# A change to a kernel

A Trainium2 kernel in raw Bass. Each change is traced through the code before it is run; then its result is given, and at the end why.

## The inputs

From the reference program:

~~~python
D_MODEL = 1024
BATCH = 1
SEQ = 512
DEPTH = 1
EPS = 1e-6
N_MOD = 6
CONV_WIDTH = D_MODEL
CONV_KERNEL = 31
MLSTM_HEADS = 4
MLSTM_HEAD_DIM = D_MODEL // MLSTM_HEADS
MLSTM_WIDTH = MLSTM_HEADS * MLSTM_HEAD_DIM
QK_CONV = 4
CHUNK = 64
D_FF = ((8 * D_MODEL + 3 * 256 - 1) // (3 * 256)) * 256
N_GLU = 2 * CONV_WIDTH
N_QK = 2 * MLSTM_WIDTH
N_V = MLSTM_WIDTH
N_O = MLSTM_WIDTH
N_IF = 2 * MLSTM_HEADS
N_MERGE = 2 * D_MODEL
N_IN = N_GLU + N_QK + N_V + N_O + N_IF + N_MERGE
IN_SPLITS = (N_GLU, N_GLU + N_QK, N_GLU + N_QK + N_V, N_GLU + N_QK + N_V + N_O,
             N_GLU + N_QK + N_V + N_O + N_IF)
F_BIAS_OFFSET = N_GLU + N_QK + N_V + N_O + MLSTM_HEADS
DEPTH_2 = 2
N_MIXERS = 3
BLOCK = 128
ROPE_THETA = 500000.0
ROPE_FRAC = 4
NEG_INF = -1e30
A_HEADS = 8
A_QK_DIM = 128
A_ROPE_DIM = A_QK_DIM // ROPE_FRAC
A_NOPE_DIM = A_QK_DIM - A_ROPE_DIM
A_V_DIM = 128
A_KV_RANK = 256
IDX_HEADS = 16
IDX_DIM = 64
TOPK_MAX = 256
B_HEADS = 16
B_KV_HEADS = 4
B_WINDOW = 128
def setup_inputs(seed=0):
    out = dict(first_inputs(seed))
    for name, value in second_inputs(seed + 1).items():
        if name != "x":
            out[name + "_2"] = value
    return out
def setup_inputs(seed=0):
    import zlib
    import numpy as np
    out = dict(_drawn_inputs(seed))
    spreads = {}
    factors = {'conv_dw_b': 5.385,
     'conv_ln_b': 8.0,
     'b_conv_pw': 5.262,
     'qk_conv_b': 8.0,
     'mlstm_norm_g': 3.018,
     'g_mem_2': 8.0,
     'g_final_2': 8.7,
     'a_kv_norm_2': 8.0,
     'b_sinks_2': 30.759,
     'f_conv_b_2': 17.639,
     'g_ffn_2': 8.0}
    for name, (base, spread) in spreads.items():
        noise = np.random.default_rng([zlib.crc32(name.encode()), seed]).standard_normal(out[name].shape)
        drawn = base * np.exp(spread * noise) if base else spread * noise
        out[name] = __import__('jax').numpy.asarray(drawn.astype(out[name].dtype))
    for name, factor in factors.items():
        out[name] = (out[name] * factor).astype(out[name].dtype)
    return out
~~~

## The kernel

This version passes the check below. Parts that the changes do not touch are left out, as marked.

~~~python
from contextlib import ExitStack
import concourse.bass as bass
import concourse.mybir as mybir
import numpy as np
F32 = mybir.dt.float32
F32R = mybir.dt.float32r
I32 = mybir.dt.int32
ACT = mybir.ActivationFunctionType
ALU = mybir.AluOpType
AX = mybir.AxisListType.X
P = 128
T = 512
TB = T // P
D = 1024
DT = D // P
# ... lines 16 to 48 left out
    first, loaded, split, before, n, count = {}, {}, [], [], 0, [0, 0]
    for name, jobs in STAGES:
        first[name] = n
# ... lines 52 to 58 left out
FIRST, LOADED, JOB_SPLIT, SPLITS_BEFORE = job_table()
# ... lines 60 to 138 left out
class Steps:
    def __init__(self, eng, sem):
        self.eng, self.sem, self.base, self.n = eng, sem, 0, 0
    def did(self, ins):
        ins.then_inc(self.sem, 1)
        self.n += 1
    def settle(self, but=0):
        if not isinstance(self.base, int) or self.n > but:
            self.eng.wait_ge(self.sem, self.base + self.n - but)
# ... lines 148 to 153 left out
def build(nc, io):
    ctx = ExitStack()
    with ctx:
# ... lines 157 to 206 left out
        v_bias = trig[:, 2:4, :].rearrange("p a b -> p (a b)")
# ... lines 208 to 225 left out
        w_split = [split_region(f"w_split{p}", 2, DT * 2 * P) for p in range(2)]
# ... lines 227 to 237 left out
        RING = 4
# ... lines 239 to 266 left out
        banks = [ctx.enter_context(nc.psum_tensor(f"bank{i}", [P, T], F32)) for i in range(8)]
        weights_in = [sem("weights_in0"), sem("weights_in1")]
# ... lines 269 to 271 left out
        hi_ready = [sem("hi_ready0"), sem("hi_ready1")]
        lo_ready = [sem("lo_ready0"), sem("lo_ready1")]
        product_done = [sem("product_done0"), sem("product_done1")]
        bank_free = [sem("bank_free0"), sem("bank_free1")]
        act_steps, dve_steps, pool_steps = sem("act_steps"), sem("dve_steps"), sem("pool_steps")
        S = {n: sem(n) for n in (
            "start_ready mix_square0 mix_square1 rows_inverse rows_spread half_upper half_lower rows_ready "
            "mem_square mem_ready x_in ada_rows_done ada_rows_copied ada_first_done ada_begun ada_summed ada_copied ada_cols_done "
            "gates_zero gate_cum gate_ready cols_in cons_in consts_in pos_in vbias_in vbias_sums mem_in out_written pads_zero silu_c_ready modg_ready angle_ready "
            "square_ready square_used root_ready norm_ready norm_scaled norm_hi hid_hi_ready hid_ready sig_ready qk_raw conv4_begun conv4_ready conv_begun conv_taken "
            "softplus_ready g_turned decay_ready g_cols_ready nm_ready em_ready "
# ... lines 283 to 299 left out
        def slot(p, kc, n):
            return wslots[:, p * SLOT:p * SLOT + kc * n].rearrange("p (c n) -> p c n", n=n)
        JOBS = dict(STAGES)
        SIZE = {name: (OUT_K * P if name in ("a_out", "b_out") else DT * 2 * P) for name in SPLIT}
# ... lines 304 to 306 left out
        def pairs(eng, name, first=0, end=None):
# ... lines 308 to 316 left out
        def one(name, j):
            n = FIRST[name] + j
            return n % 2, n // 2
# ... lines 320 to 358 left out
        def norm_split(act, name, shift=None, first=0, end=DT):
            for c in range(first, end):
                n = SPLIT_TILES_BEFORE[name] + c
                act.wait_ge(S["norm_scaled"], n + 1)
# ... lines 363 to 395 left out
        def late_dve(dve, steps, norm, name, gate=None):
# ... lines 397 to 414 left out
            for j in range(DT):
# ... lines 416 to 418 left out
                dve.wait_ge(product_done[p], use + 1)
# ... lines 420 to 429 left out
                nc.vector.scalar_tensor_tensor(out=h_split[1][:, j, :], in0=bank, scalar=late_gain(norm, j), in1=h_split[0][:, j, :].bitcast(F32),
                                               op0=ALU.mult, op1=ALU.subtract).then_inc(S["late_ready"], 1)
# ... lines 432 to 453 left out
        def norm_dve(dve, steps, name, src, dst, gain, shift=None):
# ... lines 455 to 471 left out
        def norm_dve_split(dve, steps, name, src, gain, shift=None):
# ... lines 473 to 476 left out
            def scaled(c):
                if c >= 2:
                    dve.wait_ge(S["norm_ready"], TILES_BEFORE[name] + c - 1)
                nc.vector.scalar_tensor_tensor(out=banks[6 + c % 2][:], in0=src[:, c, :], scalar=gain(c), in1=root(name)[:],
                                               op0=ALU.mult, op1=ALU.mult).then_inc(S["norm_scaled"], 1)
            def lower(c):
                n = SPLIT_TILES_BEFORE[name] + c
                dve.wait_ge(S["norm_scaled"], n + 1)
# ... lines 485 to 544 left out
        def _(sp):
            w_in = io["w_in"].rearrange("(c p) n -> p c n", p=P)
            sp.dma_start(cols[:], io["columns"]).then_inc(S["cols_in"], 16)
            sp.dma_start(cons[:, 0:EARLY_CONSTS], io["constants"][:, 0:EARLY_CONSTS]).then_inc(S["cons_in"], 16)
            def fetch(name, kc, width, pieces, i, u, p):
                for lo, hi, src in pieces:
                    sp.dma_start(slot(p, kc, width)[:, :, lo:hi], src[:, :, 2 * i + u, :]).then_inc(weights_in[p], 16)
            def load(name, kc, width, pieces, also=None):
# ... lines 553 to 561 left out
                for i, u, p, use in pairs(sp, name, first):
                    if split:
                        sp.wait_ge(lo_ready[p], SPLITS_BEFORE[n0 + u] + i)
                    else:
                        sp.wait_ge(product_done[p], use)
# ... lines 567 to 569 left out
            def slot_free(n):
                p = n % 2
                before = slot_before(n)
                if JOB_SPLIT[before]:
                    sp.wait_ge(lo_ready[p], SPLITS_BEFORE[n])
                else:
                    sp.wait_ge(product_done[p], before // 2 + 1)
            def cut(w, lo, hi, n):
                return w[:, :, lo:hi].rearrange("p c (j n) -> p c j n", n=n)
            def load_one(name, j, kc, width, pieces):
                p, use = one(name, j)
                slot_free(FIRST[name] + j)
                for lo, hi, src in pieces:
                    sp.dma_start(slot(p, kc, width)[:, :, lo:hi], src).then_inc(weights_in[p], 16)
# ... lines 584 to 590 left out
            def load_glu(j):
# ... lines 592 to 594 left out
                sp.dma_start(slot(p, 1, DT * 2 * P)[:, 0, :], io["w_glu"][j]).then_inc(weights_in[p], 16)
            for half in range(2):
                sp.dma_start(xT[:, 4 * half:4 * half + 4, :].rearrange("p a b -> p (a b)"),
                             io["x"][:, 4 * T * half:4 * T * (half + 1)]).then_inc(x_first_in[half], 16)
            for c in range(DT):
                sp.dma_start(ada_first[c], io["w_ada_first"][c]).then_inc(ada_first_in[c], 16)
# ... lines 601 to 603 left out
            sp.dma_start(cons[:, EARLY_CONSTS:], io["constants"][:, EARLY_CONSTS:]).then_inc(S["consts_in"], 16)
# ... lines 605 to 616 left out
            sp.dma_start(memT, io["mem"].rearrange("(c p) t -> p c t", p=P)).then_inc(S["mem_in"], 16)
            sp.wait_ge(S["num_ready"], HEADS)
            sp.dma_start(pos_int, io["positions"]).then_inc(S["pos_in"], 16)
            load("conv_pw", DT, 2 * P, [(0, 2 * P, cut(io["w_conv_pw"][0].rearrange("(c p) n -> p c n", p=P), 0, D, 2 * P))])
            load("mix_out", DT, 2 * P, [(0, 2 * P, cut(io["w_out"][0].rearrange("(c p) n -> p c n", p=P), 0, D, 2 * P))])
            def load_mem(k):
# ... lines 623 to 626 left out
                sp.dma_start(mem_weights[k], io["w_mem_kv_2"][k].rearrange("(c p) n -> p c n", p=P)).then_inc(S["mem_weights_in"], 16)
# ... lines 628 to 645 left out
            for c in range(2):
                sp.dma_start(slot(p, 2, D).rearrange("p c (h n) -> p c h n", n=P)[:, c, :, 32:P], uk[:, c]).then_inc(weights_in[p], 16)
# ... lines 648 to 658 left out
            for c in range(LAST_POOL, DT):
                sp.wait_ge(S["norm_ready"], TILES_BEFORE["last"] + c - LAST_POOL + 1)
                sp.dma_start(io["out"].rearrange("(c p) t -> p c t", p=P)[:, c, :], xT[:, c, :]).then_inc(S["out_written"], 16)
            sp.wait_ge(S["out_written"], 16 * DT)
        @block.tensor
        def _(pe):
            def job(p, kc, width, rhs, tiles):
# ... lines 666 to 670 left out
                last.then_inc(product_done[p], 1)
            def product(name, kc, width, rhs, tiles=2, norm=None):
                def turn(i, u, p, use):
                    pe.wait_ge(weights_in[p], weights_of(name, u, i))
# ... lines 675 to 697 left out
            def split_job(p, kc, width, rhs, waits, tiles=2, split=None, between=(), late=None):
# ... lines 699 to 712 left out
                last.then_inc(product_done[p], 1)
            def split_product(name, kc, width, rhs, waits, tiles=2, also=None, norm=None, split=None):
                def turn(i, u, p, use):
                    pe.wait_ge(lo_ready[p], SPLITS_BEFORE[FIRST[name] + u] + i + 1)
# ... lines 717 to 721 left out
            def late_product(name, norm, late=True):
                for i, u, p, use in turn_of(name, 0):
                    pe.wait_ge(lo_ready[p], SPLITS_BEFORE[FIRST[name] + u] + 1)
                    pe.wait_ge(bank_free[p], use + 1)
                    split_job(p, DT, 2 * P, h_parts, ("late_ready", LATE_TILES[norm]) if u == 0 else None, late=norm if late and u == 0 else None)
                for i, u, p, use in pairs(pe, name, 1):
                    pe.wait_ge(lo_ready[p], SPLITS_BEFORE[FIRST[name] + u] + i + 1)
                    pe.wait_ge(bank_free[p], use + 1)
                    split_job(p, DT, 2 * P, h_parts, None)
            def start_split(name, j):
                p, use = one(name, j)
                pe.wait_ge(lo_ready[p], SPLITS_BEFORE[FIRST[name] + j] + 1)
                pe.wait_ge(bank_free[p], use + 1)
                return p
            def start_one(name, j):
                p, use = one(name, j)
                pe.wait_ge(weights_in[p], LOADED[FIRST[name] + j])
                pe.wait_ge(bank_free[p], use + 1)
                return p
            def product_one(name, j, kc, sizes, rhs, width=T):
                p = start_one(name, j)
                w = slot(p, kc, sum(sizes))
# ... lines 744 to 748 left out
                last.then_inc(product_done[p], 1)
            h_parts = lambda c, part: h_split[part][:, c, :]
# ... lines 751 to 775 left out
            def shift_scale(c):
# ... lines 777 to 786 left out
                last.then_inc(S["ada_rows_done"], 1)
            def to_columns(c):
                pe.wait_ge(S["ada_rows_copied"], c + 1)
                if c:
                    pe.wait_ge(S["norm_scaled"], c)
# ... lines 792 to 795 left out
            def start_next(name, j):
                p, use = one(name, j)
                pe.wait_ge(lo_ready[p], SPLITS_BEFORE[FIRST[name] + j] + 1)
# ... lines 799 to 804 left out
                    last = nc.tensor.matmul(banks[7][:, at:at + 1], ada_sums[:, m * P:(m + 1) * P], con("one", 1), start=True, stop=True)
                last.then_inc(S["ada_cols_done"], 1)
            p, use = one("glu", 0)
            w = [w_split[p][:, part, :].rearrange("p (c n) -> p c n", n=2 * P) for part in range(2)]
            def first_part(c, m):
                if (c, m) == (0, 0):
                    pe.wait_ge(S["half_lower"], 1)
                    pe.wait_ge(bank_free[p], use + 1)
                if (c, m) == (DT // 2, 0):
                    pe.wait_ge(lo_ready[p], SPLITS_BEFORE[FIRST["glu"]] + 1)
                if m == 0:
                    pe.wait_ge(S["norm_ready"], c + 1)
                for wp, hp in ((0, 0), (0, 1), (1, 0)):
                    last = nc.tensor.matmul(banks[2 * p + m][:], w[wp][:, c, m * P:(m + 1) * P], h_parts(c, hp),
# ... lines 819 to 824 stand in the diff
                if c < 2:
                    keep_clock(2, P)
                if c == 0:
                    pe.wait_ge(S["pads_zero"], 1)
# ... lines 829 to 854 stand in the diff
                    modulation((j - 3) // 2)
            for j in range(8):
                split_job(start_next("qk", j), DT, 2 * P, h_parts, None)
                if j % 2:
                    modulation((j + 5) // 2)
            split_job(start_next("gates", 0), DT, P, h_parts, None, tiles=1)
            for j in range(4):
# ... lines 862 to 864 left out
                else:
                    pe.wait_ge(S["half_lower"], 3)
                    pe.wait_ge(bank_free[p], use + 1)
                w = [w_split[p][:, part, :].rearrange("p (c n) -> p c n", n=2 * P) for part in range(2)]
                for b in range(TB):
                    for c in range(DT):
                        if (j, b, c) == (0, 0, DT // 2):
                            pe.wait_ge(lo_ready[p], SPLITS_BEFORE[FIRST["v"]] + 1)
                        for hp, wp in ((0, 0), (0, 1), (1, 0)):
                            last = nc.tensor.matmul(banks[2 * p + b // 2][:, (b % 2) * 2 * P:(b % 2 + 1) * 2 * P],
                                                    h_split[hp][:, c, b * P:(b + 1) * P], w[wp][:, c, :],
                                                    start=(c == 0 and wp + hp == 0), stop=(c == DT - 1 and hp == 1))
                last.then_inc(product_done[p], 1)
# ... lines 878 to 887 left out
            def tile_product(k, between=None):
                name, j, m = ("o", "merge_mlstm")[k // 8], k % 8 // 2, k % 2
                p, use = one(name, j)
                if m == 0:
                    pe.wait_ge(lo_ready[p], SPLITS_BEFORE[FIRST[name] + j] + 1)
                if k >= 2:
                    pe.wait_ge(S["tile_free"], k - 1)
                w = [w_split[p][:, part, :].rearrange("p (c n) -> p c n", n=2 * P) for part in range(2)]
                for c in range(DT):
                    for wp, hp in ((0, 0), (0, 1), (1, 0)):
                        last = nc.tensor.matmul(banks[m][:], w[wp][:, c, m * P:(m + 1) * P], h_parts(c, hp),
                                                start=(c == 0 and wp + hp == 0), stop=(c == DT - 1 and wp == 1))
                    if between and c == between[0]:
                        between[1]()
                last.then_inc(product_done[p] if m else S["tile_done"], 1)
# ... lines 903 to 928 left out
                        nc.tensor.matmul(banks[6][32 * q:32 * q + 32, 0:P], con("one", 32), probs_t[:, j, q * P:(q + 1) * P],
                                         start=(j == 0), stop=(j == q))
# ... lines 931 to 990 left out
            def memory_kv(name, k, between=None):
                pe.wait_ge(S["mem_weights_in"], 16 * (k + 1))
                pe.wait_ge(S["mem_ready"], DT)
                for j in range(2):
# ... lines 995 to 1004 left out
                    last.then_inc(product_done[p], 1)
# ... lines 1006 to 1067 left out
            def heads_part(name, j, k):
                p, use = one(name, j)
                before = GROUPS_BEFORE[k] // TB
                pe.wait_ge(lo_ready[p], SPLITS_BEFORE[FIRST[name] + j] + 1)
                pe.wait_ge(bank_free[p], use + 1)
                w = [w_split_out[p][:, part, :].rearrange("p (c n) -> p c n", n=P) for part in range(2)]
                for c in range(OUT_K):
# ... lines 1075 to 1078 left out
                    if c == OUT_K - 1:
                        last.then_inc(product_done[p], 1)
                    yield c
            def output(name, k, fill):
# ... lines 1083 to 1094 left out
                for i, u, p, use in pairs(pe, name, 1):
                    pe.wait_ge(lo_ready[p], SPLITS_BEFORE[FIRST[name] + u] + i + 1)
# ... lines 1097 to 1145 left out
            for i in range(2 * DT * 3):
                m, c = divmod(i // 3, DT)
                wp, hp = ((0, 0), (0, 1), (1, 0))[i % 3]
                last = nc.tensor.matmul(banks[2 * p + m][:], w[wp][:, c, m * P:(m + 1) * P], h_parts(c, hp),
                                        start=(c == 0 and wp + hp == 0), stop=(c == DT - 1 and wp == 1))
                if i == 2 * DT * 3 - 1:
                    last.then_inc(product_done[p], 1)
# ... lines 1153 to 1164 left out
            for hd in range(A_HEADS):
# ... lines 1166 to 1169 left out
                for c in range(2):
                    last = nc.tensor.matmul(k_bank(hd)[:], slot(p, 2, D)[:, c, hd * P:(hd + 1) * P], kv_low[:, c, :], start=(c == 0), stop=(c == 1))
                last.then_inc(S["k_made"] if hd < A_HEADS - 1 else product_done[p], 1)
# ... lines 1173 to 1175 left out
            for n in range(2 * TB):
# ... lines 1177 to 1181 left out
                for c in range(2):
                    last = nc.tensor.matmul(banks[6 + n % 2][:], kv_low[:, c, b * P:(b + 1) * P],
                                            slot(p, 2, D)[:, c, half * T:(half + 1) * T], start=(c == 0), stop=(c == 1))
                last.then_inc(S["v_made"] if n < 2 * TB - 1 else product_done[p], 1)
# ... lines 1186 to 1196 left out
                last = nc.tensor.matmul(banks[4][:, b:b + 1], rstd[0:1, b * P:(b + 1) * P], con("one", 1, 1), start=True, stop=True)
            last.then_inc(S["late_cols"], 1)
            split_job(start_split("b_k", 0), DT, 2 * P, h_parts, None)
# ... lines 1200 to 1210 left out
            w = [w_split[p][:, part, :].rearrange("p (c n) -> p c n", n=2 * P) for part in range(2)]
            for b in range(TB):
                for c in range(DT):
                    for hp, wp in ((0, 0), (0, 1), (1, 0)):
                        last = nc.tensor.matmul(banks[2 * p + b // 2][:, (b % 2) * 2 * P:(b % 2 + 1) * 2 * P],
                                                h_split[hp][:, c, b * P:(b + 1) * P], w[wp][:, c, :],
                                                start=(c == 0 and wp + hp == 0), stop=(c == DT - 1 and hp == 1))
                    if c % 4 == 3 and b * 2 + c // 4 < 7:
                        partners.pop(0)()
            last.then_inc(product_done[p], 1)
            p = start_split("b_qmem", 0)
            mem_part = [w_split[p][:, part, :].rearrange("p (c n) -> p c n", n=2 * P) for part in range(2)]
            between = partners + dups
            def mem_queries(k):
                m, c = divmod(k, DT)
                for wp, hp in ((0, 0), (0, 1), (1, 0)):
                    last = nc.tensor.matmul(banks[2 * p + m][:], mem_part[wp][:, c, m * P:(m + 1) * P], h_parts(c, hp),
                                            start=(c == 0 and wp + hp == 0), stop=(c == DT - 1 and wp == 1))
                if k == 2 * DT - 1:
                    last.then_inc(product_done[p], 1)
# ... lines 1231 to 1244 left out
                    nc.tensor.matmul(banks[7][:], con("one"), trig[:, 0, :], start=True, stop=True)
# ... lines 1246 to 1261 left out
        def _(act):
# ... lines 1263 to 1270 left out
            nc.scalar.activation(small[:, 112:113], con("eps", 1), ACT.Sqrt)
            for c in range(0, DT, 2):
                if c % 4 == 0:
                    act.wait_ge(x_first_in[c // 4], 16)
                if c >= 2:
                    act.wait_ge(S["square_used"], c - 1)
# ... lines 1277 to 1283 stand in the diff
                if n >= 2:
                    act.wait_ge(product_done[p], slot_before(n) // 2 + 1)
                nc.scalar.activation(split_of(JOB_STAGE[n], p)[:, 0, 0:size], slot(p, 1, size)[:, 0, :], ACT.Copy).then_inc(hi_ready[p], 1)
            def split_first(name, u):
                split_job(FIRST[name] + u)
            def split_after(name, j, take):
                n = slot_after(FIRST[name] + j)
# ... lines 1291 to 1293 left out
            def split_ahead(name, take=None, last_first=False):
                turns = JOBS[name] // 2
                for i, u, p, use in pairs(act, name, 0, turns - 1):
                    if name in SPLIT:
                        size = SIZE[name]
                        act.wait_ge(weights_in[p], weights_of(name, u, i + 1))
                        act.wait_ge(product_done[p], use + 1)
                        nc.scalar.activation(split_of(name, p)[:, 0, 0:size], slot(p, 1, size)[:, 0, :], ACT.Copy).then_inc(hi_ready[p], 1)
# ... lines 1302 to 1323 left out
            w_ada = io["w_ada"].rearrange("(c p) n -> p c n", p=P)
            def load_ada(k):
                act.dma_start(ada_ring[k % 2], w_ada[:, :, k * T:(k + 1) * T]).then_inc(ada_in[k % 2], 16)
            def take_rows(c):
                act.wait_ge(S["ada_rows_done"], c + 1)
                if c >= 2:
                    act.wait_ge(S["ada_first_done"], c - 1)
# ... lines 1331 to 1340 stand in the diff
                p, use = one(name, j)
                act.wait_ge(weights_in[p], LOADED[n])
                if n >= 2:
# ... lines 1344 to 1350 stand in the diff
            for hd in range(HEADS):
                nc.scalar.activation(ada_sums[:, 0:2 * P], v_bias[:, hd * 2 * P:(hd + 1) * 2 * P], ACT.Copy,
                                     scale=-1.0 / (2 * P), accum_out=small[:, 80 + hd:81 + hd]).then_inc(S["vbias_sums"], 1)
                act.wait_ge(S["vbias_sums"], hd + 1)
            def begin_ada(k):
                act.wait_ge(ada_in[k % 2], 16 * (k // 2 + 1))
                if k:
# ... lines 1358 to 1369 left out
            def begin_conv(pair):
                for c in (2 * pair, 2 * pair + 1):
                    p, use = one("glu", c)
# ... lines 1373 to 1383 left out
            def started(name, j):
# ... lines 1385 to 1389 left out
                else:
                    act.wait_ge(product_done[p], use + 1)
# ... lines 1392 to 1394 left out
            for j in range(8):
                p = started("glu", j)
# ... lines 1397 to 1403 left out
            for j in range(8):
                if j < 7:
                    p = started("qk", j)
                else:
                    p, use = one("qk", j)
                    act.wait_ge(product_done[p], use + 1)
# ... lines 1410 to 1417 left out
                if j == 7:
                    split_halves("v", 0)
# ... lines 1420 to 1436 left out
            steps.settle()
            steps.did(nc.scalar.activation(soft, soft, ACT.Exp, scale=-1.0))
            steps.settle()
            nc.scalar.activation(soft, soft, ACT.Ln, bias=1.0).then_inc(S["softplus_ready"], 1)
            for j in range(4):
                if j < 3:
                    p = started("v", j)
                else:
                    p, use = one("v", j)
                    act.wait_ge(product_done[p], use + 1)
# ... lines 1447 to 1458 left out
            def take_tile(k):
                name, j, m = ("o", "merge_mlstm")[k // 8], k % 8 // 2, k % 2
                if m:
                    p, use = one(name, j)
                    act.wait_ge(product_done[p], use + 1)
# ... lines 1464 to 1549 left out
            act.dma_start(xT[:].rearrange("p a b -> p (a b)"), io["x"]).then_inc(S["x_in"], 16)
# ... lines 1551 to 1554 left out
            def ffn(k):
                for half, (t0, tiles) in enumerate(HALVES):
                    def take(i, u, p, use):
                        n = FT * k + t0 + 2 * i + u
                        act.wait_ge(product_done[p], use + 1)
# ... lines 1560 to 1573 left out
                if k == 2:
# ... lines 1575 to 1581 left out
                    for c in range(LAST_POOL):
                        act.wait_ge(S["pool_tiles"], DT + A_HEADS + c + 1)
                        act.dma_start(io["out"].rearrange("(c p) t -> p c t", p=P)[:, c, :], xT[:, c, :]).then_inc(S["out_written"], 16)
# ... lines 1585 to 1601 left out
            def out_of_job(name, j, parts):
                p, use = one(name, j)
                act.wait_ge(product_done[p], use + 1)
# ... lines 1605 to 1613 left out
            def take_tiles(dst):
                def take(i, u, p, use):
                    act.wait_ge(product_done[p], use + 1)
# ... lines 1617 to 1620 left out
            def attend(k, output):
                g0, groups = GROUPS_BEFORE[k], ATTENTION[k] + ATTENTION[k + 1]
                def exps(g):
# ... lines 1624 to 1630 left out
                    for e, (lo, w) in enumerate(heads):
                        part = probs[:, n % RING, lo:lo + w + with_sink]
# ... lines 1633 to 1684 left out
            for hd in range(A_HEADS):
                if hd < A_HEADS - 1:
                    act.wait_ge(S["k_made"], hd + 1)
                else:
                    act.wait_ge(product_done[p], use + 1)
# ... lines 1690 to 1692 left out
            for n in range(2 * TB):
# ... lines 1694 to 1696 left out
                else:
                    act.wait_ge(product_done[p], use + 1)
# ... lines 1699 to 1714 left out
            act.wait_ge(product_done[p], use + 1)
# ... lines 1716 to 1727 left out
        def _(dve):
# ... lines 1729 to 1739 left out
            steps.settle()
# ... lines 1741 to 1753 left out
            def first_lower(c):
                dve.wait_ge(S["norm_hi"], c + 1)
                dve.wait_ge(S["norm_scaled"], c + 1)
                nc.vector.scalar_tensor_tensor(out=h_split[1][:, c, :], in0=banks[6 + c % 2][:], scalar=mod[:, c:c + 1],
                                               in1=h_split[0][:, c, :].bitcast(F32), op0=ALU.add, op1=ALU.subtract).then_inc(S["norm_ready"], 1)
            for c in range(DT):
                dve.wait_ge(S["ada_first_done"], c + 1)
                steps.settle()
                steps.did(nc.vector.tensor_tensor(mod[:, c:c + 1], banks[2][:, 2 * c:2 * c + 1], col("b_ada", c), ALU.add))
                steps.did(nc.vector.scalar_tensor_tensor(out=modg[:, 0, c:c + 1], in0=banks[2][:, 2 * c + 1:2 * c + 2], scalar=scale_bias[:, c:c + 1],
                                                         in1=col("norm_mix_g", c), op0=ALU.add, op1=ALU.mult))
                steps.settle()
                if c == 0:
                    dve.wait_ge(S["rows_spread"], 1)
                if c >= 2:
# ... lines 1769 to 1777 stand in the diff
                for c in range(first, end):
                    if c > 1:
                        steps.settle()
                    ins = nc.vector.scalar_tensor_tensor(out=banks[6][:], in0=ada_ring[k % 2][:, c, :], scalar=silu_c[:, c:c + 1],
                                                         in1=banks[6][:], op0=ALU.mult, op1=ALU.add)
                    if c < DT - 1:
# ... lines 1784 to 1788 left out
            def conv_taps(first, end):
                for s in range(first, end):
# ... lines 1791 to 1795 left out
                    else:
                        steps.settle(1 if s > first and r < PAIR - 1 else 0)
# ... lines 1798 to 1809 left out
            for hd in range(HEADS):
                part = v_bias[:, hd * 2 * P:(hd + 1) * 2 * P]
                steps.did(nc.vector.tensor_scalar(part, part, vb[:, hd:hd + 1], None, ALU.add))
            for j in range(8):
                p, use = one("glu", j)
# ... lines 1815 to 1819 left out
            for j in range(8):
                p, use = one("qk", j)
                for k in range(QW - 1):
                    for m in range(2):
# ... lines 1824 to 1826 left out
                        else:
                            steps.settle(0 if (k, m) == (QW - 2, 1) else 1)
# ... lines 1829 to 1837 left out
            def gate_rows():
# ... lines 1839 to 1842 left out
                steps.settle()
# ... lines 1844 to 1847 left out
                steps.settle()
                steps.did(nc.vector.tensor_tensor(logf, logf, soft, ALU.subtract))
                steps.settle()
                nc.vector.tensor_tensor_scan(cum_f, ones_row, logf, 0.0, ALU.mult, ALU.add).then_inc(S["gate_cum"], 1)
                dve.wait_ge(S["gate_cum"], 1)
                nc.vector.tensor_tensor(g_row, g_row, cum_f, ALU.subtract).then_inc(S["gate_ready"], 1)
                dve.wait_ge(S["gate_ready"], 1)
                steps.did(nc.vector.tensor_tensor_scan(neg_m, g_row, g_row, 0.0, ALU.max, ALU.max))
                steps.settle()
                steps.did(nc.vector.scalar_tensor_tensor(out=em_row, in0=cum_f, scalar=-1.0, in1=neg_m, op0=ALU.mult, op1=ALU.subtract))
                steps.settle()
                nc.vector.tensor_scalar(em_row, em_row, LARGEST_LOG, None, ALU.min).then_inc(S["nm_ready"], 1)
                nc.vector.tensor_scalar(neg_m, neg_m, -1.0, None, ALU.mult).then_inc(S["nm_ready"], 1)
            for j in range(4):
                p, use = one("v", j)
                means = small[:, 64 + TB * j:64 + TB * (j + 1)]
                for b in range(TB):
                    dve.wait_ge(S["v_sums_ready"], TB * j + TB // 2 * (b // 2 + 1))
                    last = nc.vector.scalar_tensor_tensor(out=v_tok[:, b, j * 2 * P:(j + 1) * 2 * P],
                                                          in0=banks[2 * p + b // 2][:, (b % 2) * 2 * P:(b % 2 + 1) * 2 * P], scalar=means[:, b:b + 1],
                                                          in1=v_bias[:, j * 2 * P:(j + 1) * 2 * P], op0=ALU.add, op1=ALU.add)
# ... lines 1869 to 1942 left out
            for c in range(DT):
                nc.vector.tensor_tensor(conv(c), conv(c), banks[4][:], ALU.subtract).then_inc(S["ln_dev"], 1)
# ... lines 1945 to 1951 left out
            for c in range(DT):
                dve.wait_ge(S["conv_hi_ready"], c + 1)
                nc.vector.tensor_tensor(conv_split[1][:, c, :], conv(c), conv_split[0][:, c, :].bitcast(F32),
                                        ALU.subtract).then_inc(S["conv_lo_ready"], 1)
# ... lines 1956 to 1975 left out
            for j in range(4):
                p, use = one("conv_pw", j)
                dve.wait_ge(product_done[p], use + 1)
# ... lines 1979 to 1987 left out
                for m in range(2):
                    out, t = banks[2 * p + m][:], 2 * j + m
                    dve.wait_ge(S["mixed_hi_ready"], t + 1)
                    nc.vector.tensor_tensor(mixed_split[1][:, t, :], out, mixed_split[0][:, t, :].bitcast(F32),
                                            ALU.subtract).then_inc(S["mixed_lo_ready"], 1)
# ... lines 1993 to 2003 left out
            def residual(name, tiles, gate=None, norm=None):
                def turn(i, u, p, use):
                    dve.wait_ge(product_done[p], use + 1)
# ... lines 2007 to 2042 left out
            def hidden(n, t, tiles, p, use):
# ... lines 2044 to 2046 left out
                nc.vector.tensor_tensor(hid[1][:, 0:tiles, :][:, t, :], banks[2 * p][:], hid[0][:, 0:tiles, :][:, t, :].bitcast(F32),
                                        ALU.subtract).then_inc(S["hid_ready"], 1)
# ... lines 2049 to 2065 left out
            def scaled_job(name, j, parts):
                p, use = one(name, j)
                dve.wait_ge(product_done[p], use + 1)
# ... lines 2069 to 2094 left out
            def attend(k, early=None):
# ... lines 2096 to 2123 left out
                def weights(g):
                    n = g0 + g
                    steps.settle()
                    for e, (lo, w) in enumerate(groups[g]["heads"]):
                        part = probs[:, n % RING, lo:lo + w]
                        last = nc.vector.tensor_scalar(part, part, stat(n, e), None, ALU.mult)
                    last.then_inc(S["at_probs"], 1)
                def lower(g):
# ... lines 2132 to 2134 left out
                    nc.vector.tensor_tensor(out, unit_bank(n // TB)[:], upper.bitcast(F32), ALU.subtract).then_inc(S["at_low"], 1)
# ... lines 2136 to 2148 left out
            def ffn(k):
                for half, (t0, tiles) in enumerate(HALVES):
                    w3, _ = conv3_of(k, t0, tiles)
                    for i, u, p, use in pairs(dve, f"ffn{k}_up{half}"):
# ... lines 2153 to 2156 left out
                        dve.wait_ge(product_done[p], use + 1)
# ... lines 2158 to 2211 left out
            for b in range(1, TB):
# ... lines 2213 to 2215 left out
                steps.settle()
                steps.did(nc.vector.tensor_tensor(diagonal, diagonal, con("after_fill"), ALU.add))
                for k in range(TOPK // 8):
# ... lines 2219 to 2221 left out
                    steps.settle()
                    steps.did(nc.vector.max(small[:, 96:104], left))
                    steps.settle()
                    steps.did(nc.vector.match_replace(left, small[:, 96:104], left, CHOSEN))
                steps.settle()
                steps.did(nc.vector.tensor_scalar(left, left, CHOSEN, None, ALU.is_equal))
                steps.settle()
                steps.did(nc.vector.tensor_scalar(left, left, -1.0, -NEG, ALU.add, ALU.mult))
            steps.settle()
# ... lines 2231 to 2250 left out
        def _(pool):
            steps = Steps(pool, pool_steps)
            def lower_weights(name, p, before, pieces=1):
                size, part = SIZE[name], split_of(name, p)
                pool.wait_ge(hi_ready[p], before + 1)
                for k in range(pieces):
                    cols_of = slice(k * size // pieces, (k + 1) * size // pieces)
                    last = nc.gpsimd.tensor_tensor(part[:, 1, cols_of], slot(p, 1, size)[:, 0, cols_of], part[:, 0, cols_of].bitcast(F32),
                                                   ALU.subtract)
                last.then_inc(lo_ready[p], 1)
            def split_weights(*names, first=0):
                for name in names:
                    if first == "turn":
                        for i, u, p, use in turn_of(name, 0):
                            lower_weights(name, p, SPLITS_BEFORE[FIRST[name] + u])
                    elif JOBS[name] > 2:
                        for i, u, p, use in pairs(pool, name, first):
                            lower_weights(name, p, SPLITS_BEFORE[FIRST[name] + u] + i)
                    else:
                        for n in range(FIRST[name], FIRST[name] + JOBS[name]):
                            lower_weights(name, n % 2, SPLITS_BEFORE[n])
            def ffn(k):
                split_weights(*(name for name, _ in ffn_stages(k)))
            def lower_job(name, j, pieces=1):
                n = FIRST[name] + j
                lower_weights(name, n % 2, SPLITS_BEFORE[n], pieces)
            def lower_halves(name, j, nth):
                p, size = one(name, j)[0], SIZE[name]
                pool.wait_ge(S["half_upper"], nth)
                half = size // 2
                raw = slot(p, 1, size)[:, 0, :]
                nc.gpsimd.tensor_tensor(w_split[p][:, 1, 0:half], raw[:, 0:half], w_split[p][:, 0, 0:half].bitcast(F32),
                                        ALU.subtract).then_inc(S["half_lower"], 1)
                pool.wait_ge(hi_ready[p], SPLITS_BEFORE[FIRST[name] + j] + 1)
                nc.gpsimd.tensor_tensor(w_split[p][:, 1, half:size], raw[:, half:size], w_split[p][:, 0, half:size].bitcast(F32),
                                        ALU.subtract).then_inc(lo_ready[p], 1)
            steps.did(nc.gpsimd.memset(quarter[:], 0.0))
            steps.settle()
            for q in range(4):
                last = nc.gpsimd.memset(quarter[32 * q:32 * q + 1, q * P:(q + 1) * P], 1.0)
                if q < 3:
                    steps.did(last)
# ... lines 2293 to 2310 stand in the diff
                lower_job("glu", j)
            for j in range(7):
                lower_job("qk", j)
            p, use = one("gates", 0)
            pool.wait_ge(lo_ready[p], SPLITS_BEFORE[FIRST["gates"]])
# ... lines 2316 to 2322 stand in the diff
                lower_job("o", j)
            def gated(hd):
                for t in (2 * hd, 2 * hd + 1):
                    pool.wait_ge(S["hm_ready"], t + 1)
                    nc.gpsimd.tensor_tensor(qk[:, t, QW - 1:], qk[:, t, QW - 1:], o_gate[:, t, :], ALU.mult).then_inc(S["pool_tiles"], 1)
            for j in range(4):
                lower_job("merge_mlstm", j)
# ... lines 2330 to 2371 left out
            pool.wait_ge(lo_ready[p], SPLITS_BEFORE[FIRST["a_uk"]])
            nc.gpsimd.memset(slot(p, 2, D).rearrange("p c (h n) -> p c h n", n=P)[:, :, :, 0:32], 0.0).then_inc(S["uk_pad_zero"], 1)
# ... lines 2374 to 2402 left out
def kernel(**inputs):
# ... lines 2404 to 2430 left out
    feeds = {
        "w_ada_first": shift_scale.reshape(DT, P, -1), "w_ada": w_ada[:, 2 * D:], "w_glu": w_glu.reshape(DT, P, -1), "w_in": w_in[:, 2 * D:],
        "columns": columns, "constants": constants(), "x": by_rows(a["x"][0].T).reshape(P, -1), "v_bias": np.broadcast_to(b_in[None, 4 * D:5 * D], (P, D)),
# ... lines 2434 to 2440 left out
    io = {k: nc.dram_tensor(f"in_{k}", v.shape, mybir.dt.from_np(v.dtype), kind="ExternalInput").ap() for k, v in feeds.items()}
    io["out"] = nc.dram_tensor("out", (D, T), F32, kind="ExternalOutput").ap()
# ... lines 2443 to 2445 left out
~~~

## The check

Each version is built for the chip and then run in the instruction-level simulator with its race detector on. The run must end, and the outputs must be finite and agree with the reference within bounds. A version can fail by a data race, a semaphore race, a deadlock, NaN or inf, wrong values, a read of memory that it has not written, or a refusal by the build. The simulator fills memory that was never written with NaN and refuses most reads of bytes that still belong to an earlier tile.

## Change 1, to the kernel above

~~~diff
--- before.py
+++ after.py
@@ -819,6 +819,22 @@
                                             start=(c == 0 and wp + hp == 0), stop=(c == DT - 1 and wp == 1))
                 if (c, m) == (DT - 1, 1):
                     last.then_inc(product_done[p], 1)
+            p2, use2 = one("glu", 1)
+            w2 = [w_split[p2][:, part, :].rearrange("p (c n) -> p c n", n=2 * P) for part in range(2)]
+            def second_part(c):
+                if c == 0:
+                    pe.wait_ge(bank_free[p2], use2 + 1)
+                    pe.wait_ge(S["half_lower"], 2)
+                if c == DT // 2:
+                    pe.wait_ge(lo_ready[p2], SPLITS_BEFORE[FIRST["glu"] + 1] + 1)
+                for m in (1, 0):
+                    if (c, m) == (0, 0):
+                        pe.wait_ge(S["norm_scaled"], DT)
+                    for wp, hp in ((0, 0), (0, 1), (1, 0)):
+                        last = nc.tensor.matmul(banks[2 * p2 + m][:], w2[wp][:, c, m * P:(m + 1) * P], h_parts(c, hp),
+                                                start=(c == 0 and wp + hp == 0), stop=(c == DT - 1 and wp == 1))
+                if c == DT - 1:
+                    last.then_inc(product_done[p2], 1)
             for c in range(DT + 2):
                 if c < DT:
                     shift_scale(c)
@@ -829,26 +845,17 @@
                     pe.wait_ge(S["rows_inverse"], 1)
                     spread_rows(banks[5], rstd, P).then_inc(S["rows_spread"], 1)
                 if c >= 2:
-                    first_part(c - 2, 0)
+                    first_part(c - 2, 1)
                 if c < DT:
                     to_columns(c)
                 if c == 0:
                     keep_clock(5)
-                if c >= 2:
-                    first_part(c - 2, 1)
-            p, use = one("glu", 1)
-            pe.wait_ge(bank_free[p], use + 1)
-            w = [w_split[p][:, part, :].rearrange("p (c n) -> p c n", n=2 * P) for part in range(2)]
-            for c in range(DT):
-                if c == 0:
-                    pe.wait_ge(S["half_lower"], 2)
-                if c == DT // 2:
-                    pe.wait_ge(lo_ready[p], SPLITS_BEFORE[FIRST["glu"] + 1] + 1)
-                for m in range(2):
-                    for wp, hp in ((0, 0), (0, 1), (1, 0)):
-                        last = nc.tensor.matmul(banks[2 * p + m][:], w[wp][:, c, m * P:(m + 1) * P], h_parts(c, hp),
-                                                start=(c == 0 and wp + hp == 0), stop=(c == DT - 1 and wp == 1))
-            last.then_inc(product_done[p], 1)
+                if c == DT:
+                    second_part(0)
+                if 1 <= c <= DT:
+                    first_part(c - 1, 0)
+            for c in range(1, DT):
+                second_part(c)
             for j in range(2, 8):
                 split_job(start_next("glu", j), DT, 2 * P, h_parts, None)
                 if j >= 3 and j % 2:
@@ -1277,7 +1284,6 @@
                 nc.scalar.activation(square[:, 0, :], xT[:, c, :], ACT.Square).then_inc(S["mix_square0"], 1)
             act.wait_ge(S["square_used"], DT)
             nc.scalar.activation(rstd[:, 0:P], banks[4][:, 0:P], ACT.Sqrt, bias=con("eps", 1)).then_inc(S["root_ready"], 1)
-            act.dma_start(v_bias, io["v_bias"]).then_inc(S["vbias_in"], 16)
             def split_job(n):
                 p, size = n % 2, SIZE[JOB_STAGE[n]]
                 act.wait_ge(weights_in[p], LOADED[n])
@@ -1331,10 +1337,10 @@
                 nc.scalar.activation(ada_rows[:, c % 2, :], banks[3][:, 0:2 * P], ACT.Copy).then_inc(S["ada_rows_copied"], 1)
             take_rows(0)
             norm_split(act, "mix", lambda c: mod[:, c:c + 1], 0, 1)
-            take_rows(1)
             for c in range(1, DT):
-                if c + 1 < DT:
-                    take_rows(c + 1)
+                take_rows(c)
+                if c == 5:
+                    act.dma_start(v_bias, io["v_bias"]).then_inc(S["vbias_in"], 16)
                 norm_split(act, "mix", lambda c: mod[:, c:c + 1], c, c + 1)
             def split_halves(name, j):
                 n, size = FIRST[name] + j, SIZE[name]
@@ -1344,7 +1350,6 @@
                     act.wait_ge(product_done[p], slot_before(n) // 2 + 1)
                 for lo, ready in ((0, S["half_upper"]), (size // 2, hi_ready[p])):
                     nc.scalar.activation(w_split[p][:, 0, lo:lo + size // 2], slot(p, 1, size)[:, 0, lo:lo + size // 2], ACT.Copy).then_inc(ready, 1)
-            split_halves("glu", 1)
             load_ada(0)
             load_ada(1)
             act.wait_ge(S["vbias_in"], 16)
@@ -1769,9 +1774,7 @@
                     dve.wait_ge(S["norm_ready"], c - 1)
                 nc.vector.scalar_tensor_tensor(out=banks[6 + c % 2][:], in0=xT[:, c, :], scalar=modg[:, 0, c:c + 1], in1=banks[5][:],
                                                op0=ALU.mult, op1=ALU.mult).then_inc(S["norm_scaled"], 1)
-                if c:
-                    first_lower(c - 1)
-            first_lower(DT - 1)
+                first_lower(c)
             def ada_sum(k, first, end):
                 if first == 1:
                     dve.wait_ge(S["ada_begun"], k + 1)
@@ -2293,18 +2296,20 @@
             last.then_inc(S["pads_zero"], 1)
             steps.settle()
             pool.wait_ge(S["pads_zero"], 1)
-            pool.wait_ge(weights_in[0], LOADED[0])
-            raw, size = slot(0, 1, DT * 2 * P)[:, 0, :], DT * 2 * P
+            size = DT * 2 * P
             first, second = slice(0, size // 2), slice(size // 2, size)
-            steps.did(nc.gpsimd.tensor_copy(w_split[0][:, 0, first], raw[:, first]))
-            steps.settle()
-            nc.gpsimd.tensor_tensor(w_split[0][:, 1, first], raw[:, first], w_split[0][:, 0, first].bitcast(F32),
-                                    ALU.subtract).then_inc(S["half_lower"], 1)
-            nc.gpsimd.tensor_copy(w_split[0][:, 0, second], raw[:, second]).then_inc(hi_ready[0], 1)
-            pool.wait_ge(hi_ready[0], 1)
-            nc.gpsimd.tensor_tensor(w_split[0][:, 1, second], raw[:, second], w_split[0][:, 0, second].bitcast(F32),
-                                    ALU.subtract).then_inc(lo_ready[0], 1)
-            lower_halves("glu", 1, 1)
+            for p in range(2):
+                pool.wait_ge(weights_in[p], LOADED[p])
+                raw = slot(p, 1, size)[:, 0, :]
+                steps.did(nc.gpsimd.tensor_copy(w_split[p][:, 0, first], raw[:, first]))
+                steps.settle()
+                nc.gpsimd.tensor_tensor(w_split[p][:, 1, first], raw[:, first], w_split[p][:, 0, first].bitcast(F32),
+                                        ALU.subtract).then_inc(S["half_lower"], 1)
+                nc.gpsimd.tensor_copy(w_split[p][:, 0, second], raw[:, second]).then_inc(hi_ready[p], 1)
+                pool.wait_ge(hi_ready[p], 1)
+                nc.gpsimd.tensor_tensor(w_split[p][:, 1, second], raw[:, second], w_split[p][:, 0, second].bitcast(F32),
+                                        ALU.subtract).then_inc(lo_ready[p], 1)
+            pool.wait_ge(S["ada_rows_done"], DT)
             nc.gpsimd.memset(a_pad[:, :, 0:KW - 1], 0.0).then_inc(S["pads_zero"], 1)
             nc.gpsimd.memset(qk[:, :, 0:QW - 1], 0.0).then_inc(S["pads_zero"], 1)
             for j in range(2, 8):
@@ -2316,7 +2321,7 @@
             nc.gpsimd.memset(slot(p, DT, P), 0.0).then_inc(S["gates_zero"], 1)
             lower_job("qk", 7)
             lower_job("gates", 0)
-            lower_halves("v", 0, 2)
+            lower_halves("v", 0, 1)
             for j in range(1, 4):
                 lower_job("v", j)
             for j in range(4):
~~~

### Trace

1. The hunks in diff order.
   - PE, new `second_part`: glu job 1, `w_split[1]`, banks 2 and 3, waits on `bank_free[1]`, `half_lower`, `lo_ready[1]`, `norm_scaled`.
   - PE loop: `first_part(c-2, 1)` now precedes `to_columns(c)`; `first_part(c-1, 0)` comes at the end for c = 1..8; `second_part(0)` runs at c = 8, and 1..7 after the loop.
   - ACT: the `v_bias` DMA moves from before the loop to c = 5.
   - ACT: `take_rows(c)` now directly precedes `norm_split(c)`.
   - ACT: `split_halves("glu", 1)` goes, with its `hi_ready[1]` and `half_upper` increments.
   - DVE: `first_lower(c)` follows the scaling of tile c at once.
   - Pool: glu weights 0 and 1 are both split there; `ada_rows_done >= DT` is awaited before the pad memsets.
   - Pool: `lower_halves("v", 0, 2)` becomes `("v", 0, 1)`.

2. Are PE, ACT and DVE free of a cycle in the new order? First trip, c = 0: `shift_scale(0)` raises `ada_rows_done` to 1, and PE performs the spread that raises `rows_spread`. `to_columns(0)` waits `ada_rows_copied >= 1`, given by `take_rows(0)`. DVE then has `ada_first_done` 1, computes mod and modg, scales into bank 6 (`norm_scaled` 1) and enters `first_lower(0)`, waiting `norm_hi >= 1`. ACT's next item after `take_rows(0)` is `norm_split(0)`, which needs only `norm_scaled >= 1`. So `norm_ready` reaches 1 without further PE work.
   At c = 1, `shift_scale(1)` lets ACT run `take_rows(1)`. `to_columns(1)` needs `ada_rows_copied` 2 and `norm_scaled` 1, both available. `first_part(0, 0)` then needs `norm_ready` 1, `half_lower` 1 and `bank_free[0]`.

3. Middle trip, c = 5. `first_part(3, 1)` runs on bank 1; tile 3 was waited for by `first_part(3, 0)` in trip 4. ACT's `take_rows(5)` needs `ada_rows_done` 6 and `ada_first_done` 4, both raised by trips no later than this one. `to_columns(5)` needs `norm_scaled` 5; scaling tile 4 needs `norm_ready >= 3` and `ada_first_done` 5, from trip 4. `first_part(4, 0)` needs `norm_ready` 5 and the glu-0 `lo_ready` wait, which sits at `(DT // 2, 0)` and therefore precedes `(4, 1)` in trip 6. Every dependency points backwards, so the cycle question closes.

4. Last trips. c = 8: `first_part(6, 1)`, then `second_part(0)`, then `first_part(7, 0)` with `norm_ready >= 8`. c = 9: `first_part(7, 1)`, which raises `product_done[0]`. Each of the 16 (c, m) pairs is covered once: m = 0 by c = 1..8, m = 1 by c = 2..9. Start falls on tile 0 and stop on tile 7 for each bank, so the sums are complete.

5. Does `second_part(0)` collide with the ada use of banks 2 and 3? It starts with m = 1, bank 3, whose ACT reader is `ada_rows[...], banks[3][:, 0:2 * P]`. `to_columns(7)` already waited `ada_rows_copied >= 8`, so ACT has finished. Before m = 0, bank 2, stands `pe.wait_ge(S["norm_scaled"], DT)`. DVE reads bank 2 for mod and modg, calls `steps.settle()` and only then scales, so `norm_scaled` 8 proves that its last bank-2 read ended. PE's own earlier writes there precede in program order, as the Trainium skill's PSUM page states for matmuls.
   Bits: start=True clears them for the whole bank; banks 2 and 3 hold nothing still needed. Each bank has one open group at a time, so interleaving with banks 0 and 1 does not break accumulation.

6. Are h tiles ready for `second_part`? Tile 0 was waited for in trip 1. Tiles 1..7 run after `norm_ready >= 8` in trip 8. The weights' lower half is guarded by `half_lower` 2 and the upper by `lo_ready[1]` at c = 4. Closures: `first_part` reads outer `p` and `w`; the new code uses `p2`, `w2`, so glu 0's bindings persist through trip 9.
   The first increment of `bank_free[1]` is in omitted lines. Printed waits show no need for a later PE event, but the producer itself is not printed.

7. DVE and banks 6/7. Scaling tile c overwrites bank 6 + c % 2 after tile c-2. `first_lower(c-2)` precedes it in the queue and `norm_ready >= c-1` is awaited, which itself follows ACT's `norm_hi` for that tile. `first_lower(c)` waits `norm_scaled` and `norm_hi` at c+1, so ACT and DVE do not read one bank together. This closes.

8. Semaphore counts. `half_lower`: Pool gives 1 and 2 for glu 0 and 1, then 3 for v; PE waits 1, 2, 3. `half_upper`: its glu increment is gone, so v gives 1 and Pool waits 1. `hi_ready[1]`: Pool supplies the first increment instead of ACT, so totals are unchanged. Could ACT's job-3 increment satisfy Pool's wait for 1? That ACT copy waits `product_done[1] >= 1`, which follows PE's `lo_ready[1]` wait, which follows Pool's wait. Ordered.

9. Pool data path, p = 1. `weights_in[1]` is awaited at `LOADED[1]` (job 1, slot 1). The first-half copy is followed by `settle`, so the subtract reads finished bytes; the second half uses the `hi_ready[p]` wait. That honours the skill's GPSIMD warning that consecutive Pool instructions are no barrier between cores. Operands are SBUF only, legal for Pool. Refilling slot 1 still waits `lo_ready[1]`, and ACT no longer reads that slot for glu 1. Later uses of Pool's `p` are rebound by `one("gates", 0)`.

10. What did the removed wait on `half_upper` 1 protect? It placed the `a_pad` and `qk` memsets after ACT had passed all rows and norm tiles. The replacement orders them after every `shift_scale` matmul, hence after reads of `ada_first`. Whether other early buffers, such as xT, overlay those pads is in omitted allocation lines; likewise whether `w_split[1]`, now written earlier, overlays one. No printed line shows such an overlay.

11. `v_bias` moves later only; ACT still waits `vbias_in >= 16` before reading it. `load_ada(0)` now comes without the split before it, but ACT has passed `ada_rows_done` 8 and the `norm_scaled` 8 wait. `steps.did` on Pool only adds to a running count.

12. No printed line yields a fault. The riskiest new access is `second_part(0)` on bank 2, beside DVE's last mod read; `pe.wait_ge(S["norm_scaled"], DT)` closes it. The remaining doubt is a hidden overlay exposed by the earlier `w_split[1]` writes or pad memsets, which would be a data race. The forecast is a pass.

Verdict before the run: it passes the check (chance of passing: 80 in 100).

### Result

The version passed the check. It also gave the right result on a Trainium2 chip.

## Why change 1 passed

A near version failed with a data race:

~~~text
PsumBankConflict: PSUM bank conflict (core 0): PE WRITE(bank2) and the earlier DVE READ(bank2) both use PSUM bank 2, partitions 0-31, and nothing orders them: the earlier instruction is DVE instruction #41 and engine PE is only synchronized with DVE instructions through #39.
[cut]
~~~

From that version to this one:

~~~diff
--- before.py
+++ after.py
@@ -828,5 +828,7 @@
                 if c == DT // 2:
                     pe.wait_ge(lo_ready[p2], SPLITS_BEFORE[FIRST["glu"] + 1] + 1)
-                for m in range(2):
+                for m in (1, 0):
+                    if (c, m) == (0, 0):
+                        pe.wait_ge(S["norm_scaled"], DT)
                     for wp, hp in ((0, 0), (0, 1), (1, 0)):
                         last = nc.tensor.matmul(banks[2 * p2 + m][:], w2[wp][:, c, m * P:(m + 1) * P], h_parts(c, hp),
@@ -2308,4 +2310,5 @@
                 nc.gpsimd.tensor_tensor(w_split[p][:, 1, second], raw[:, second], w_split[p][:, 0, second].bitcast(F32),
                                         ALU.subtract).then_inc(lo_ready[p], 1)
+            pool.wait_ge(S["ada_rows_done"], DT)
             nc.gpsimd.memset(a_pad[:, :, 0:KW - 1], 0.0).then_inc(S["pads_zero"], 1)
             nc.gpsimd.memset(qk[:, :, 0:QW - 1], 0.0).then_inc(S["pads_zero"], 1)
~~~

The easiest place to break was bank 2. DVE reads it for each tile: `mod[:, c:c + 1], banks[2][:, 2 * c:2 * c + 1]` and `modg`. `second_part(0)` overwrites it with glu job 1.

The near version looped `for m in range(2)`, so bank 2 came first. PE's printed waits on DVE before it end with two: `pe.wait_ge(S["norm_scaled"], c)` in `to_columns(7)`, that is 7, which covers the reads up to tile 6 only, and then the `norm_ready` wait of `first_part(6, 0)`, also 7, which adds no more than tile 6. The mod and modg reads of tile 7 were unordered. That fits the message: PE is synchronized through DVE #39 and the read is #41 (likely one of the tile-7 reads).

Here bank 3 comes first, and before `m = 0` stands `pe.wait_ge(S["norm_scaled"], DT)`. DVE settles after those reads and then issues the eighth scaling, so a count of 8 proves that both reads completed. The rule is in the message and in the Trainium skill's PSUM page: two engines on one bank and quadrant need ordering. The near version also lacked `pool.wait_ge(S["ada_rows_done"], DT)`; the message says nothing of that wait.

The trace in hindsight. The forecast was right. Step 5 decided it: it named bank 2, the last DVE reads and the wait for 8.

Step 3 is right in "scaling tile 4 needs `norm_ready >= 3`": the line is `dve.wait_ge(S["norm_ready"], c - 1)`, with c = 4. Step 7's `norm_ready >= c-1` agrees with it. Recounted: 16 (c, m) pairs, `half_lower` 1 to 3, `half_upper` 1. 

Step 6 rested on the unprinted first increment of `bank_free[1]`, step 10 on unprinted allocations. The pass settles both doubts for the simulator, and the correct chip result agrees, without revealing the hidden lines.

To carry over. When a matmul is moved earlier into a PSUM bank that another engine still reads, check that PE's last wait covers that engine's final read, not the one before it.
